# A change to a kernel

A Trainium2 kernel in Tile. Each change is traced through the code before it is run; then its result is given, and at the end why.

## The reference

~~~python
import math
import jax, jax.numpy as jnp
from jax import lax
import numpy as np
D_MODEL = 1024
BATCH = 1
SEQ = 1024
DEPTH = 2
N_MIXERS = 2
Q_BLOCK = 128
EPS = 1e-6
POS_OFFSET_MAX = 4096
MLA_HEADS = 16
MLA_NOPE = 64
MLA_ROPE = 32
MLA_V = 64
MLA_Q_RANK = 384
MLA_KV_RANK = 256
ROPE_BASE = 10000.0
MLA_GATE = MLA_HEADS * MLA_V
MLA_IN = MLA_Q_RANK + MLA_KV_RANK + MLA_ROPE + MLA_GATE
DIFF_HD = 64
DIFF_HEADS = D_MODEL // (2 * DIFF_HD)
DIFF_W = DIFF_HEADS * 2 * DIFF_HD
DIFF_IN = 4 * DIFF_W
N_MLA = (DEPTH + 1) // 2
N_DIFF = DEPTH // 2
kernel_name = "hybrid_mla_diffattn_adaln_encoder"
def rmsnorm(x, g):
    xf = x.astype(jnp.float32)
    y = xf * lax.rsqrt(jnp.mean(xf * xf, axis=-1, keepdims=True) + EPS)
    return (y * g.astype(jnp.float32)).astype(x.dtype)
def blockwise(fn, *arrs):
    b, s = arrs[0].shape[:2]
    nb = s // Q_BLOCK
    blocks = tuple(a.reshape((b, nb, Q_BLOCK) + a.shape[2:]).swapaxes(0, 1) for a in arrs)
    out = lax.map(fn, blocks)
    return out.swapaxes(0, 1).reshape((b, s) + out.shape[3:])
def rope_tables(positions):
    inv = ROPE_BASE ** (-jnp.arange(0, MLA_ROPE, 2, dtype=jnp.float32) / MLA_ROPE)
    ang = positions.astype(jnp.float32)[..., None] * inv
    return jnp.cos(ang), jnp.sin(ang)
def apply_rope(x, cos, sin):
    half = x.shape[-1] // 2
    x1, x2 = x[..., :half], x[..., half:]
    cos = cos.astype(x.dtype)
    sin = sin.astype(x.dtype)
    return jnp.concatenate([x1 * cos - x2 * sin, x1 * sin + x2 * cos], axis=-1)
def mla_mixer(h, positions, w_in, q_norm_g, w_q_up, kv_norm_g, w_kv_up, w_o):
    b, s, _ = h.shape
    proj = h @ w_in
    o1 = MLA_Q_RANK
    o2 = o1 + MLA_KV_RANK
    o3 = o2 + MLA_ROPE
    q_lat, kv_lat, k_rope, gate = proj[..., :o1], proj[..., o1:o2], proj[..., o2:o3], proj[..., o3:]
    q = (rmsnorm(q_lat, q_norm_g) @ w_q_up).reshape(b, s, MLA_HEADS, MLA_NOPE + MLA_ROPE)
    kv = (rmsnorm(kv_lat, kv_norm_g) @ w_kv_up).reshape(b, s, MLA_HEADS, MLA_NOPE + MLA_V)
    k_nope, v = kv[..., :MLA_NOPE], kv[..., MLA_NOPE:]
    cos, sin = rope_tables(positions)
    scale = (MLA_NOPE + MLA_ROPE) ** -0.5
    q_nope = q[..., :MLA_NOPE] * scale
    q_rope = apply_rope(q[..., MLA_NOPE:], cos[:, :, None], sin[:, :, None]) * scale
    k_rope = apply_rope(k_rope, cos, sin)
    def block(args):
        qn, qr = args
        sc = (jnp.einsum('bqhd,bkhd->bhqk', qn, k_nope)
              + jnp.einsum('bqhd,bkd->bhqk', qr, k_rope))
        p = jax.nn.softmax(sc.astype(jnp.float32), axis=-1)
        return jnp.einsum('bhqk,bkhd->bqhd', p.astype(v.dtype), v)
    o = blockwise(block, q_nope, q_rope)
    return (o.reshape(b, s, MLA_GATE) * jax.nn.silu(gate)) @ w_o
def diff_mixer(h, positions, w_in, lq1, lk1, lq2, lk2, head_g, w_o, lambda_init):
    b, s, _ = h.shape
    proj = h @ w_in
    q, k, v, gate = (proj[..., i * DIFF_W:(i + 1) * DIFF_W] for i in range(4))
    q = q.reshape(b, s, DIFF_HEADS, 2, DIFF_HD) * (DIFF_HD ** -0.5)
    k = k.reshape(b, s, DIFF_HEADS, 2, DIFF_HD)
    v = v.reshape(b, s, DIFF_HEADS, 2 * DIFF_HD)
    lam = (jnp.exp(jnp.sum(lq1.astype(jnp.float32) * lk1.astype(jnp.float32)))
           - jnp.exp(jnp.sum(lq2.astype(jnp.float32) * lk2.astype(jnp.float32)))
           + lambda_init)
    slopes = jnp.exp2(-8.0 * jnp.arange(1, DIFF_HEADS + 1, dtype=jnp.float32) / DIFF_HEADS)
    def block(args):
        qb, pb = args
        sc = jnp.einsum('bqhcd,bkhcd->bhcqk', qb, k).astype(jnp.float32)
        dist = jnp.abs(pb[:, :, None] - positions[:, None, :]).astype(jnp.float32)
        bias = -slopes[None, :, None, None, None] * dist[:, None, None]
        p = jax.nn.softmax(sc + bias, axis=-1)
        a = p[:, :, 0] - lam * p[:, :, 1]
        return jnp.einsum('bhqk,bkhd->bqhd', a.astype(v.dtype), v)
    o = blockwise(block, q, positions)
    o = rmsnorm(o, head_g) * (1.0 - lambda_init)
    return (o.reshape(b, s, DIFF_W) * jax.nn.silu(gate)) @ w_o
def setup_inputs(seed: int = 0) -> dict:
    key = jax.random.key(seed)
    ks = jax.random.split(key, 24)
    f32 = jnp.float32
    D = D_MODEL
    def nrm(k, shape, fan_in):
        return jax.random.normal(k, shape, f32) * (fan_in ** -0.5)
    def gain(k, shape):
        return 1.0 + 0.02 * jax.random.normal(k, shape, f32)
    x = jax.random.normal(ks[0], (BATCH, SEQ, D), f32)
    c = jax.random.normal(ks[1], (BATCH, D), f32)
    offs = jax.random.randint(ks[2], (BATCH, 1), 0, POS_OFFSET_MAX, dtype=jnp.int32)
    positions = (offs + jnp.arange(SEQ, dtype=jnp.int32)[None, :]).astype(jnp.int32)
    return {
        "x": x,
        "c": c,
        "positions": positions,
        "ada_w": nrm(ks[3], (DEPTH, D, 3 * D), D),
        "ada_b": 0.02 * jax.random.normal(ks[4], (DEPTH, 3 * D), f32),
        "norm_g": gain(ks[5], (DEPTH, D)),
        "mla_w_in": nrm(ks[6], (N_MLA, D, MLA_IN), D),
        "mla_q_norm_g": gain(ks[7], (N_MLA, MLA_Q_RANK)),
        "mla_w_q_up": nrm(ks[8], (N_MLA, MLA_Q_RANK, MLA_HEADS * (MLA_NOPE + MLA_ROPE)), MLA_Q_RANK),
        "mla_kv_norm_g": gain(ks[9], (N_MLA, MLA_KV_RANK)),
        "mla_w_kv_up": nrm(ks[10], (N_MLA, MLA_KV_RANK, MLA_HEADS * (MLA_NOPE + MLA_V)), MLA_KV_RANK),
        "mla_w_o": nrm(ks[11], (N_MLA, MLA_GATE, D), MLA_GATE),
        "diff_w_in": nrm(ks[12], (N_DIFF, D, DIFF_IN), D),
        "diff_lq1": 0.1 * jax.random.normal(ks[13], (N_DIFF, DIFF_HD), f32),
        "diff_lk1": 0.1 * jax.random.normal(ks[14], (N_DIFF, DIFF_HD), f32),
        "diff_lq2": 0.1 * jax.random.normal(ks[15], (N_DIFF, DIFF_HD), f32),
        "diff_lk2": 0.1 * jax.random.normal(ks[16], (N_DIFF, DIFF_HD), f32),
        "diff_head_g": gain(ks[17], (N_DIFF, 2 * DIFF_HD)),
        "diff_w_o": nrm(ks[18], (N_DIFF, DIFF_W, D), DIFF_W),
        "final_g": gain(ks[19], (D,)),
    }
def reference(x, c, positions, ada_w, ada_b, norm_g,
              mla_w_in, mla_q_norm_g, mla_w_q_up, mla_kv_norm_g, mla_w_kv_up, mla_w_o,
              diff_w_in, diff_lq1, diff_lk1, diff_lq2, diff_lk2, diff_head_g, diff_w_o,
              final_g):
    c_act = jax.nn.silu(c)
    for i in range(DEPTH):
        mod = c_act @ ada_w[i] + ada_b[i]
        shift, scale, gate = mod[:, :D_MODEL], mod[:, D_MODEL:2 * D_MODEL], mod[:, 2 * D_MODEL:]
        h = rmsnorm(x, norm_g[i]) * (1.0 + scale[:, None, :]) + shift[:, None, :]
        j = i // N_MIXERS
        if i % N_MIXERS == 0:
            y = mla_mixer(h, positions, mla_w_in[j], mla_q_norm_g[j], mla_w_q_up[j],
                          mla_kv_norm_g[j], mla_w_kv_up[j], mla_w_o[j])
        else:
            lambda_init = 0.8 - 0.6 * math.exp(-0.3 * i)
            y = diff_mixer(h, positions, diff_w_in[j], diff_lq1[j], diff_lk1[j],
                           diff_lq2[j], diff_lk2[j], diff_head_g[j], diff_w_o[j], lambda_init)
        x = x + gate[:, None, :] * y
    return rmsnorm(x, final_g)
_drawn_inputs = setup_inputs
def setup_inputs(seed=0):
    import zlib
    import numpy as np
    out = dict(_drawn_inputs(seed))
    spreads = {}
    factors = {'ada_b': 2.768,
     'norm_g': 5.533,
     'mla_q_norm_g': 8.0,
     'mla_kv_norm_g': 8.0,
     'diff_lq1': 3.784,
     'diff_lk1': 5.814,
     'diff_lq2': 3.726,
     'diff_lk2': 5.218,
     'diff_head_g': 8.0,
     'final_g': 2.822}
    for name, (base, spread) in spreads.items():
        noise = np.random.default_rng([zlib.crc32(name.encode()), seed]).standard_normal(out[name].shape)
        drawn = base * np.exp(spread * noise) if base else spread * noise
        out[name] = __import__('jax').numpy.asarray(drawn.astype(out[name].dtype))
    for name, factor in factors.items():
        out[name] = (out[name] * factor).astype(out[name].dtype)
    return out
~~~

## The kernel

This version passes the check below. Parts that the changes do not touch are left out, as marked.

~~~python
import math
from contextlib import ExitStack
import concourse.bass as bass
import concourse.tile as tile
from concourse import mybir
from concourse.masks import make_identity
F32 = mybir.dt.float32
F32R = mybir.dt.float32r
I32 = mybir.dt.int32
AF = mybir.ActivationFunctionType
ALU = mybir.AluOpType
AX = mybir.AxisListType
PSUM = bass.MemoryType.PSUM
DRAM = bass.MemoryType.DRAM
P = 128
D = 1024
NT = D // P
EPS = 1e-6
NPAGES = 49
AHEAD = 2
QR, KVR, ROPE = 384, 256, 32
LAT = QR + KVR + ROPE
# ... lines 23 to 25 left out
H1 = 8
# ... lines 27 to 46 left out
def body(tc, x, c, positions, ada_w, ada_b, norm_g, mla_w_in, mla_q_norm_g, mla_w_q_up,
# ... lines 48 to 51 left out
    with ctx:
# ... lines 53 to 55 left out
        psp = ctx.enter_context(tc.tile_pool(name="ps", bufs=2, space=PSUM))
        drp = ctx.enter_context(tc.tile_pool(name="dr", bufs=1, space=DRAM))
# ... lines 58 to 62 left out
        def page(shape=(P, D), dt=F32, name="pg"):
            return pgp.tile(list(shape), dt, tag="pg", name=nm(name))
        def S_():
            return psp.tile([P, 2, 512], F32, tag="S", name=nm("S"))
        def T_():
            return psp.tile([P, 512], F32, tag="T", name=nm("T"))
        def A_():
            return psp.tile([P, 512], F32, tag="A", name=nm("A"))
        def cl(n, tag, bufs=2, dt=F32):
            return col.tile([P, n], dt, tag=tag, bufs=bufs, name=nm(tag))
        def cst(shape, name, dt=F32):
            return const.tile(list(shape), dt, name=name)
        V, A, G, T = nc.vector, nc.scalar, nc.gpsimd, nc.tensor
# ... lines 76 to 83 left out
        def lo(eng, o, i, h):
            (V if eng == "V" else G).tensor_tensor(o, i, f(h), op=ALU.subtract)
        def rsqrt_steps(v, y, t):
            V.tensor_scalar(y.bitcast(I32), v.bitcast(I32), 1, None, op0=ALU.logical_shift_right)
            yield 1
            V.tensor_scalar(y.bitcast(I32), y.bitcast(I32), -1.0, 1597463007.0, op0=ALU.mult, op1=ALU.add)
            yield 1
            for _ in range(3):
# ... lines 92 to 95 left out
                V.scalar_tensor_tensor(y, t, 1.5, y, op0=ALU.add, op1=ALU.mult)
                yield 1
        def rsqrt(v, n):
            y, t = cl(n, f"rsy{n}"), cl(n, f"rst{n}")
            for _ in rsqrt_steps(v, y, t):
                pass
            return y
# ... lines 103 to 108 left out
        class Rows:
# ... lines 110 to 112 left out
            def alloc(self, hf, js=range(4)):
                for j in js:
                    for z in range(2):
                        self.t[z, hf, j] = page((P, 2, 512), F32R, self.name)
# ... lines 117 to 123 left out
        junk = cst([P, D], "junk", mybir.dt.bfloat16)
        G.memset(ones, 1.0)
# ... lines 126 to 143 left out
        def small_columns():
            A.activation(ce, crow, AF.Tanh, scale=0.5)
            V.tensor_scalar(ce, ce, 0.5, 0.5, op0=ALU.mult, op1=ALU.add)
# ... lines 147 to 164 left out
        def row_sums(src):
            ss = cl(4, "ss")
            for j in range(4):
                A.activation(junk, src[j], AF.Square, accum_out=ss[:, j:j + 1])
            return ss
        def norm_scale(src, ss, e):
            ms = cl(4, "ms")
            V.tensor_scalar(ms, ss, 1.0 / D, EPS, op0=ALU.mult, op1=ALU.add)
            r = rsqrt(ms, 4)
            for j in range(4):
                (V if e[j % len(e)] == "V" else G).tensor_scalar(src[j], src[j], r[:, j:j + 1], 1.0, op0=ALU.mult, op1=ALU.mult)
        def transpose4(xn, kt, ps=T_):
# ... lines 177 to 180 left out
        def ada_acc(layer, part):
            def load(k):
                w = page(name="adaw")
                nc.sync.dma_start(w, ada_w[layer, k * P:(k + 1) * P, part * D:(part + 1) * D])
                return w
            ws = []
            for k in range(8 + AHEAD):
                if k < 8:
                    ws.append(load(k))
# ... lines 190 to 193 left out
                elif k > 0:
                    V.scalar_tensor_tensor(acc, ws[k], cT[:, k:k + 1], acc, op0=ALU.mult, op1=ALU.add)
                yield acc if k >= 0 else 1
        def ada_red(acc, red, part):
            for j in range(2):
# ... lines 199 to 201 left out
                V.tensor_reduce(red[:, part, 4 * j:4 * j + 4], tp.rearrange("p (a b) -> p a b", b=P),
                                axis=AX.X, op=ALU.add)
        def ada_cols(layer, accs):
            for part in range(2):
                for acc in ada_acc(layer, part):
                    yield
                accs.append(acc)
        def ada_cols_end(layer, accs, res):
            red = cst([P, 2, 8], f"ada{layer}")
            for part in range(2):
                ada_red(accs[part], red, part)
                yield
            b, a = red[:, 0, :], red[:, 1, :]
            V.tensor_tensor(red.rearrange("p a b -> p (a b)"), red.rearrange("p a b -> p (a b)"), ab[layer], op=ALU.add)
            V.scalar_tensor_tensor(a, a, 1.0, ng[layer], op0=ALU.add, op1=ALU.mult)
            res += [a, b]
        def ada_gate(layer):
            for acc in ada_acc(layer, 2):
                yield
            g = page(name="gate")
            nc.sync.dma_start(g[0:1, :], ada_b[layer:layer + 1, 2 * D:3 * D])
            yield
            V.tensor_tensor(acc[0:1, :], acc[0:1, :], g[0:1, :], op=ALU.add)
            yield
            for j in range(2):
                tp = A_()
                T.matmul(tp, ones, acc[:, j * 512:(j + 1) * 512], start=True, stop=True)
                A.activation(g[:, j * 512:(j + 1) * 512], tp, AF.Copy)
            yield
            nc.sync.dma_start(GD[layer], g)
# ... lines 232 to 235 left out
        def wload(w, c0, n):
            kn = D // n
            raws = []
            for kk in range(8 // kn):
                raw = page((P, kn, n), name="wraw")
                nc.sync.dma_start(raw, w[kk * kn * P:(kk + 1) * kn * P, c0:c0 + n].rearrange("(j p) n -> p j n", p=P))
                raws.append(raw)
            return raws, kn
        def wsplit(raws, kn):
            tiles = []
            for raw in raws:
                shape = (P, kn, D // kn)
# ... lines 248 to 250 left out
                tiles.append((h_, l_))
            return (lambda k, s: tiles[k // kn][0][:, k % kn, s]), (lambda k, s: tiles[k // kn][1][:, k % kn, s])
        def silu_of(ps, o, n):
            e = page(name="sig")[:, 0:n]
            A.activation(e, ps, AF.Tanh, scale=0.5)
            V.tensor_scalar(e, e, 0.5, 0.5, op0=ALU.mult, op1=ALU.add)
# ... lines 257 to 261 left out
        def wo_split(raw, e):
            h_, l_ = page(dt=F32R, name="woh"), page(dt=F32R, name="wol")
            hi(e, h_, raw)
            lo("P", l_, raw, h_)
            return h_, l_
        def o_split(oT, og, hf, k):
            src = og[k][:, hf * 512:(hf + 1) * 512]
            hi("A", oT.half(0, k, hf), src)
            lo("V", oT.half(1, k, hf), src, oT.half(0, k, hf))
        def out_k(ps, st, oT, wo, k, ns=(0, 1)):
            for n in ns:
                cn = slice(n * 512, (n + 1) * 512)
                o = ps[n] if isinstance(ps, tuple) else ps[:, n]
                T.matmul(o, oT.tile(0, k, st), wo[k][0][:, cn], start=k == 0, stop=False)
                T.matmul(o, oT.tile(0, k, st), wo[k][1][:, cn], start=False, stop=False)
                T.matmul(o, oT.tile(1, k, st), wo[k][0][:, cn], start=False, stop=k == 7)
        def out_mm(ps, st, oT, wo, ks):
            for n in range(2):
                for k in ks:
                    out_k(ps, st, oT, wo, k, (n,))
        def project_out(st, oT, wo, gate, res, o, ps=None):
            if ps is None:
                ps = S_()
                out_mm(ps, st, oT, wo, range(8))
            if isinstance(ps, tuple):
                for n in range(2):
                    sl = slice(n * 512, (n + 1) * 512)
                    V.tensor_tensor(o[:, sl], ps[n], gate[:, sl], op=ALU.mult)
            else:
                V.tensor_tensor(o, ps.rearrange("p a b -> p (a b)"), gate, op=ALU.mult)
            G.tensor_tensor(o, o, res, op=ALU.add)
        def pump(g, n=1):
            for _ in range(n):
                if next(g, 0) == 0:
                    return
        NL = LAT // 2
        ab1, GD = [], drp.tile([2, P, D], F32, name="GD")
        wlp = []
        def wlat(k, n, z):
            u = (k * 2 + n) * 2 + z
            if u // 3 == len(wlp):
                wlp.append(page((P, 3, NL), F32R, "wlp"))
# ... lines 304 to 315 left out
        def ada_load(c):
            ws = []
            for kk in range(2):
                for part in (0, 1):
                    w = page((P, 4, 256), name="adaw")
                    nc.sync.dma_start(w, ada_w[0, kk * 512:(kk + 1) * 512, part * D + c * 256:part * D + (c + 1) * 256]
                                      .rearrange("(j p) n -> p j n", p=P))
                    ws.append(w)
            return ws
        def wlat_load(c, ws):
            for kt in (2 * c, 2 * c + 1):
                w = page((P, 2, NL), name="wlat")
                nc.sync.dma_start(w.rearrange("p a b -> p (a b)"), mla_w_in[0, kt * P:(kt + 1) * P, 0:LAT])
                ws.append(w)
            return ws
        def ada_sums(c, ws):
            acc = accs[c] = page((P, 2, 256), name="acc")
            for k in range(8):
                for part in (0, 1):
                    w, a = ws[2 * (k // 4) + part][:, k % 4], acc[:, part]
                    if k == 0:
                        V.tensor_scalar(a, w, cT[:, 0:1], None, op0=ALU.mult)
                    else:
                        V.scalar_tensor_tensor(a, w, cT[:, k:k + 1], a, op0=ALU.mult, op1=ALU.add)
# ... lines 340 to 351 left out
        def ada_columns(c, tp):
            cs = slice(2 * c, 2 * c + 2)
            V.tensor_reduce(ab0[:, :, cs], tp.rearrange("p (q a b) -> p q a b", q=2, b=P), axis=AX.X, op=ALU.add)
            V.tensor_tensor(ab0[:, :, cs], ab0[:, :, cs], ab[0].rearrange("p (a b) -> p a b", b=8)[:, :, cs], op=ALU.add)
            V.scalar_tensor_tensor(ab0[:, 1, cs], ab0[:, 1, cs], 1.0, ng[0][:, cs], op0=ALU.add, op1=ALU.mult)
        def h0_tiles(c):
            for hf in range(2):
                hT.alloc(hf, (c,))
# ... lines 360 to 368 left out
        def xload(st):
            t = page(name="x")
            nc.sync.dma_start(t, x[0, st * P:(st + 1) * P, :])
            xt.append(t)
        with tc.manual_schedule(engines=MAN):
# ... lines 374 to 380 left out
            ss = [row_sums(xt[4 * hf:4 * hf + 4]) for hf in range(2)]
            norm_scale(xt[0:4], ss[0], "VP")
            for hf in range(2):
                for kt in range(8):
                    o, tp = xnT[kt][:, hf * 512:(hf + 1) * 512], transpose4(xt[4 * hf:4 * hf + 4], kt, A_ if kt & 2 else T_)
# ... lines 386 to 389 left out
                    if hf == 0 and kt == 3:
                        norm_scale(xt[4:8], ss[1], "VP")
# ... lines 392 to 394 left out
            acc3 += [S_(), S_(), (A_(), A_())]
            for c_ in range(4):
                if c_ + 2 < 4:
                    ws.append(wlat_load(c_ + 2, ada_load(c_ + 2)))
                sums = ada_sums(c_ + 1, ws[c_ + 1]) if c_ < 3 else iter(())
                pump(sums, 1)
                ada_columns(c_, tp)
                lat_weights(c_, ws[c_])
                for fn in h0_tiles(c_):
                    pump(sums, 2)
                    fn()
                pump(sums, 9)
# ... lines 407 to 412 left out
        for i, v in enumerate(INV_FREQ):
            G.memset(inv[:, i:i + 1], v)
# ... lines 415 to 417 left out
        for i, off in enumerate((0.25, 0.0)):
            kk, r = tr[:, 3], tr[:, 1 + i]
            V.tensor_scalar(kk, ang, 0.5 / math.pi, off, op0=ALU.mult, op1=ALU.add)
            V.tensor_scalar(kk, kk, ROUND, None, op0=ALU.add)
            V.tensor_scalar(kk, kk, ROUND, None, op0=ALU.subtract)
            src = ang
            for p in two_pi_parts():
                V.scalar_tensor_tensor(r, kk, -p, src, op0=ALU.mult, op1=ALU.add)
                src = r
            if off:
                V.tensor_scalar(r, r, 0.5 * math.pi, None, op0=ALU.add)
            V.tensor_scalar(r, r, 3.1415925, -3.1415925, op0=ALU.min, op1=ALU.max)
            A.activation(r, r, AF.Sin)
            trig.append(r)
        cosA, sinA = trig
        latH, latL, Kh, Kl, lats = [], [], [], [], {}
        def latents(st):
            if st // 4 not in lats:
                lats[st // 4] = [None] * 4, cl(4, "ssq"), cl(4, "ssk"), cl(128, "krs").rearrange("p (a b) -> p a b", b=32)
# ... lines 437 to 440 left out
            else:
                ps = S_()
# ... lines 443 to 449 left out
            A.activation(junk[:, 0:QR], t[:, 0:QR], AF.Square, accum_out=sq[:, j:j + 1])
            A.activation(junk[:, 0:KVR], t[:, QR:QR + KVR], AF.Square, accum_out=sk[:, j:j + 1])
            lat[j] = t
            x1, x2 = t[:, QR + KVR:QR + KVR + 16], t[:, QR + KVR + 16:LAT]
            cc, sn = cosA[:, st], sinA[:, st]
            tmp = cl(64, "krt")
            G.tensor_tensor(tmp[:, 0:16], x1, cc, op=ALU.mult)
            G.tensor_tensor(tmp[:, 16:32], x2, sn, op=ALU.mult)
            G.tensor_tensor(tmp[:, 32:48], x1, sn, op=ALU.mult)
            G.tensor_tensor(tmp[:, 48:64], x2, cc, op=ALU.mult)
            G.tensor_tensor(krs[:, j, 0:16], tmp[:, 0:16], tmp[:, 16:32], op=ALU.subtract)
            G.tensor_tensor(krs[:, j, 16:32], tmp[:, 32:48], tmp[:, 48:64], op=ALU.add)
        def lat_norm(hf):
            lat, sq, sk, krs = lats[hf]
            ms = cl(8, "msl")
            V.tensor_scalar(ms[:, 0:4], sq, 1.0 / QR, EPS, op0=ALU.mult, op1=ALU.add)
            V.tensor_scalar(ms[:, 4:8], sk, 1.0 / KVR, EPS, op0=ALU.mult, op1=ALU.add)
            r = rsqrt(ms, 8)
            for j in range(4):
                G.tensor_scalar(lat[j][:, 0:QR], lat[j][:, 0:QR], r[:, j:j + 1], 1.0, op0=ALU.mult, op1=ALU.mult)
                G.tensor_scalar(lat[j][:, QR:QR + KVR], lat[j][:, QR:QR + KVR], r[:, 4 + j:5 + j], 1.0, op0=ALU.mult, op1=ALU.mult)
            sl = slice(hf * 512, (hf + 1) * 512)
            for i in range(5):
                tp = transpose4(lat, i, A_ if i % 2 else T_)
                if hf == 0:
                    latH.append(page(dt=F32R, name="latH"))
                    latL.append(page(dt=F32R, name="latL"))
# ... lines 477 to 482 left out
            if hf == 0:
                Kh.append(page((QK0, D), F32R, "Kh"))
                Kl.append(page((QK0, D), F32R, "Kl"))
            hi("A", Kh[0][NOPE:QK0, sl], tp[0:ROPE, :])
            V.tensor_tensor(Kl[0][NOPE:QK0, sl], tp[0:ROPE, :], f(Kh[0][NOPE:QK0, sl]), op=ALU.subtract)
        og = {}
        OGD = drp.tile([8, P, D], F32, name="OGD")
        def gate_load(m):
            og[m] = page(name="og")
            nc.sync.dma_start(og[m], OGD[m])
        def gate_tile(w):
# ... lines 494 to 496 left out
            ps = S_()
# ... lines 498 to 500 left out
            silu_of(ps.rearrange("p a b -> p (a b)"), o, D)
            return o
        def trig_rep():
            reps = []
            for src in (cosA, sinA):
# ... lines 506 to 508 left out
                reps.append(rep)
            return reps
        def trig_T(reps):
            res = []
            for rep in reps:
                dst = page(name="trigT")
                for hf in range(2):
                    tp = A_() if hf else T_()
# ... lines 517 to 519 left out
                res.append(dst)
            return res
        RD = drp.tile([2, H0, ROPE, D], F32R, name="RD")
        def rope_load(g):
            raws = []
            for pr in range(4):
# ... lines 526 to 529 left out
                raws.append(raw)
            return raws
        def rope_split(raws):
            rwh, rwl = page((P, 3, 2, 8, 16), F32R, "rwh"), page((P, 3, 2, 8, 16), F32R, "rwl")
            for pr, raw in enumerate(raws):
# ... lines 535 to 541 left out
        def rope_half(g, w, hf):
            sl = slice(hf * 512, (hf + 1) * 512)
            px = []
            for X in range(2):
                ps = A_()
                mm3(ps, range(3), lambda k: w[0](k, X), lambda k: w[1](k, X),
                    lambda k: latH[k][:, sl], lambda k: latL[k][:, sl])
                px.append(ps)
# ... lines 550 to 555 left out
            G.tensor_tensor(m[:, 0], m[:, 0], m2[:, 0], op=ALU.subtract)
            G.tensor_tensor(m[:, 1], m[:, 1], m2[:, 1], op=ALU.add)
# ... lines 558 to 578 left out
        def v_rows(qd, s2, psum=A_):
# ... lines 580 to 615 left out
        def q_half(pr, qw, hf, psum=A_):
# ... lines 617 to 619 left out
            for i in range(2):
                h = 2 * pr + i
                q = Qt[h, hf] = page((QK0, 2, 512), F32R, "Q")
# ... lines 623 to 629 left out
        def k_half(pr, kw, hf, psum=A_):
# ... lines 631 to 652 left out
        class Unit0:
            def __init__(self, u):
                self.h, self.qt = divmod(u, 8)
            def scores(self):
# ... lines 657 to 659 left out
                self.ps = S_()
# ... lines 661 to 665 left out
            def maximum(self):
                self.m = cl(1, "m", 4)
                V.tensor_reduce(self.m, self.ps, axis=AX.XY, op=ALU.max, negate=True)
            def softmax(self):
                l = cl(1, "l", 4)
                p = self.p = page(name="p")
                A.activation(p.rearrange("p (a b) -> p a b", b=512), self.ps, AF.Exp, bias=self.m, accum_out=l)
                V.reciprocal(l, l)
                G.tensor_scalar(p, p, l, 1.0, op0=ALU.mult, op1=ALU.mult)
# ... lines 675 to 686 left out
        def pv0(h, ch):
            v = Vt[h]
            ps = A_()[:, 0:256]
# ... lines 690 to 693 left out
        def out0(h, qc, ps):
# ... lines 695 to 697 left out
            t = cl(256, "ot")
            A.activation(t[r, :], ps[ro, :], AF.Copy)
            V.tensor_tensor(t[r, :], ps[r, :], t[r, :], op=ALU.add)
            G.tensor_tensor(og[h // 2][r, sl], t[r, :], og[h // 2][r, sl], op=ALU.mult)
        fill = {}
        def at(step, fn):
            fill.setdefault(step, []).append(fn)
        W0 = {}
        for pr in range(1, H0 // 2):
            b = 16 * (pr - 1)
            at(b + 12, lambda pr=pr: gate_load(pr))
            at(b + 3, lambda pr=pr: W0.update({pr: qk_load(pr)}))
            at(b + 5, lambda pr=pr: W0.update({pr: qk_split(*W0[pr])}))
            for i, (which, hf) in enumerate((("k", 0), ("k", 1), ("q", 0), ("q", 1))):
                if which == "k":
                    at(b + 7 + 2 * i, lambda pr=pr, hf=hf: k_half(pr, W0[pr][1], hf))
                else:
                    at(b + 7 + 2 * i, lambda pr=pr, hf=hf: q_half(pr, W0[pr][0], hf))
        for qd in range(1, H0 // 4):
            b = 32 * qd - 16
            at(b - 3, lambda qd=qd: Vw.update({qd: v_load(qd)}))
            at(b - 1, lambda qd=qd: Vw.update({qd: v_split(Vw[qd])}))
            for i, s in enumerate((1, 3, 5, 15)):
                at(b + s, lambda qd=qd, i=i: v_rows(qd, i))
        gload = lambda m: wload(mla_w_in[0], LAT + m * P, P) if m < 8 else None
        raws = [gload(0)]
        DD = drp.tile([8, P, D], F32, name="DD")
        def key_rows_load():
            krow = page(dt=I32, name="krow")
            nc.sync.dma_start(krow, positions[0:1, :].to_broadcast([P, D]))
# ... lines 728 to 736 left out
        def dist_tile(qt, kph, kpl):
            d = page(name="dist")
            V.tensor_scalar(d, kph, posT[:, 8 + qt:9 + qt], 65536.0, op0=ALU.subtract, op1=ALU.mult)
            V.scalar_tensor_tensor(d, kpl, posT[:, 16 + qt:17 + qt], d, op0=ALU.subtract, op1=ALU.add)
# ... lines 741 to 746 left out
        def lambda_row(lp):
# ... lines 748 to 750 left out
            V.tensor_reduce(lsum, ltmp, axis=AX.X, op=ALU.add)
# ... lines 752 to 756 left out
            V.tensor_scalar(nlam1, nlam1, -LINIT, None, op0=ALU.add)
            yield nlam1
        for st in range(5):
            latents(st)
        w = wsplit(*raws[0])
        raws.append(gload(1))
# ... lines 763 to 768 left out
        def ada_all():
            yield from ada_cols(1, accs1)
            yield from ada_gate(0)
        ada = ada_all()
        rw, qraws, stores = None, None, []
        for m in range(8):
            if m == 6:
                qw, kw = qk_split(*qkw)
                Vw[0] = v_split(vw)
            raws.append(gload(m + 2))
            if m in (0, 3):
                qraws = rope_load(m // 3)
            pump(ada, 2)
            for fn in stores:
                fn()
            stores = []
            wn = wsplit(*raws[m + 1]) if m + 1 < 8 else None
            o = gate_tile(w)
            stores.append(lambda m=m, o=o: nc.sync.dma_start(OGD[m], o))
            pump(ada, 3)
            w = wn
            if m == 1:
                lat_norm(1)
                cosT, sinT = trig_T(reps)
            if m in (1, 4):
                rw = rope_split(qraws)
            elif m in (2, 3, 5, 6):
                g, hf = divmod(m - 2 - (m > 4), 2)
                stores.append(lambda t=rope_half(g, rw, hf): rope_store(*t))
            if m == 4:
                vw, qkw = v_load(0), qk_load(0)
            if m == 6:
                for i in (1, 2):
                    Kh.append(page((QK0, D), F32R, "Kh"))
                    Kl.append(page((QK0, D), F32R, "Kl"))
# ... lines 804 to 808 left out
                    q_half(0, qw, hf)
        for fn in stores:
            fn()
        gate_load(0)
        for i in range(4):
            v_rows(0, i, T_ if i % 2 else A_)
        NU = 8 * H0
        units = [Unit0(u) for u in range(NU)]
        chunks = [Chunk() for _ in range(NU // 2)]
        wo, wor, oT = [], [], Rows("oT")
        once = {}
        at(NU - 2, lambda: once.update(gate=row_load(GD[0])))
        at(24, lambda: once.update(lp=lambda_row(lambda_load())))
        for i in range(3):
            at(27 + 2 * i, lambda: once.update(lam=next(once["lp"])))
        at(58, lambda: once.update(rows=key_rows_load()))
        at(60, lambda: once.update(keys=key_rows(*once["rows"])))
        for i in range(8):
            at(62 + 4 * i, lambda i=i: once.update(d=dist_tile(i, *once["keys"])))
            at(63 + 4 * i, lambda: A.activation(once["d"], once["d"], AF.Abs))
            at(64 + 4 * i, lambda i=i: nc.sync.dma_start(DD[i], once["d"]))
        ada1 = ada_cols_end(1, accs1, ab1)
        for i in (26, 28, 30):
            at(i, lambda: pump(ada1))
        for k in range(8):
            at(NU - 16 + 2 * k, lambda k=k: wor.append(wo_load(mla_w_o[0], k)))
            at(NU - 15 + 2 * k, lambda k=k: wo.append(wo_split(wor[k], "A")))
        at(NU - 4, lambda: oT.alloc(0))
        for k in range(7):
            at(NU - 4 + k // 2, lambda k=k: o_split(oT, og, 0, k))
        part = []
        with tc.manual_schedule(engines=MAN):
            for u in range(-2, NU + 2):
                if u + 2 < NU:
                    units[u + 2].scores()
                if 0 <= u + 1 < NU:
                    units[u + 1].softmax()
                if u == NU:
                    part.append(S_())
                    out_mm(part[0], 0, oT, wo, range(7))
# ... lines 849 to 852 left out
                if 0 <= u < NU:
                    tps = chunks[u // 2].transposes(units[u])
                if u + 2 < NU:
                    units[u + 2].maximum()
                if 0 <= u < NU:
# ... lines 858 to 863 left out
        X1 = drp.tile([D, D], F32, name="X1")
        OD = drp.tile([H1, P, D], F32, name="OD")
        hT = Rows("hT")
        def res_tile(src, st):
            t = page(name="res")
            nc.sync.dma_start(t, src[st * P:(st + 1) * P, :])
            return t
        def out_rows0(st, res):
            o = page(name="x1")
            if st == 0:
                out_mm(part[0], 0, oT, wo, (7,))
            project_out(st, oT, wo, once["gate"], res, o, part[0] if st == 0 else None)
            nc.sync.dma_start(X1[st * P:(st + 1) * P, :], o)
            return o
        def h1_half(xn, hf):
            hT.alloc(hf)
# ... lines 880 to 889 left out
        heads = [Head(h) for h in range(H1)]
        COLS = {"Q": 0, "K": D, "V": 2 * D, "G": 3 * D}
        def block_load(kind, h):
            raw = page((P, 8, P), name="wblk")
            c0 = COLS[kind] + h * P
            nc.sync.dma_start(raw, diff_w_in[0, :, c0:c0 + P].rearrange("(j p) n -> p j n", p=P))
            return raw
# ... lines 897 to 947 left out
        def g_done(hd, hf, ps):
            if hf == 0:
                hd.g = page(name="GT")
            g = hd.g[:, hf * 512:(hf + 1) * 512]
            A.activation(g, ps, AF.Tanh, scale=0.5)
            yield
            V.tensor_scalar(g, g, 0.5, 0.5, op0=ALU.mult, op1=ALU.add)
            V.scalar_tensor_tensor(g, ps, hg, g, op0=ALU.mult, op1=ALU.mult)
        DONE = {"Q": q_done, "K": k_done, "V": v_done, "G": g_done}
        o_split(oT, og, 0, 7)
        res = res_tile(x[0], 0)
        x1 = []
        oT.alloc(1)
        gg = ada_gate(1)
        for st in range(4):
            rn = res_tile(x[0], st + 1)
            x1.append(out_rows0(st, res))
            res = rn
            pump(gg, 2)
            for k in (2 * st, 2 * st + 1):
                o_split(oT, og, 1, k)
        nlam = cst([P, 1], "nlam")
        tp = T_()
        T.matmul(tp[:, 0:1], ones[0:1, :], once["lam"], start=True, stop=True)
        V.tensor_copy(nlam, tp[:, 0:1])
        xn = x1
        norm_rows(xn, "P")
        x1 = []
        FIRST = ["K", "Q"]
        raws, wb = [], []
        for st in range(4, 8):
            rn = res_tile(x[0], st + 1) if st < 7 else None
            if 4 < st < 7:
                raws.append(block_load(FIRST[st - 5], 0))
            if st > 5:
                wb.append(block_split(raws[st - 6]))
            x1.append(out_rows0(st, res))
            res = rn
            pump(gg, 2)
            if st == 4:
                h1_half(xn, 0)
        xn = x1
        norm_rows(xn, "P")
        raws = {0: block_load("V", 0), 1: block_load("G", 0)}
        for hf in range(2):
            for i, kind in enumerate(FIRST):
                ps = S_()[:, 0]
                block_mm(ps, wb[i], hf, range(8))
                for _ in DONE[kind](heads[0], hf, ps):
                    pass
                if hf == 0 and i == 1:
                    h1_half(xn, 1)
        pump(gg, 99)
        class Unit1:
            def __init__(self, u):
                self.u = u
                self.h, self.qt = divmod(u, 8)
                self.ps, self.p, self.m = [None] * 2, [None] * 2, [None] * 2
            def scores(self, c_):
                hd = heads[self.h]
                q, k = hd.qq[self.qt // 4], hd.kk[c_]
                sl = slice((self.qt % 4) * P, (self.qt % 4 + 1) * P)
                r = slice(c_ * 64, (c_ + 1) * 64)
                ps = self.ps[c_] = S_()
# ... lines 1012 to 1015 left out
            def maximum(self, c_):
                m = self.m[c_] = cl(1, "m1", 6)
                p = self.p[c_] = page(name="p")
                V.tensor_tensor_reduce(out=p, in0=self.ps[c_].rearrange("p a b -> p (a b)"), in1=dist[self.u],
                                       op0=ALU.subtract, op1=ALU.max, scale=1.0, scalar=-3.0e38, accum_out=m)
                V.tensor_scalar(m, m, -(2.0 ** -(self.h + 1)), None, op0=ALU.mult)
            def exp(self, c_):
                p = self.p[c_]
                if c_ == 1:
                    self.l1 = cl(1, "l1", 4)
                A.activation(p, p, AF.Exp, bias=self.m[c_], scale=2.0 ** -(self.h + 1),
                             accum_out=L0[self.h][:, self.qt:self.qt + 1] if c_ == 0 else self.l1)
# ... lines 1028 to 1030 left out
            def combine(self):
                p0, p1 = self.p
                G.tensor_scalar(p1, p1, self.l1, 1.0, op0=ALU.mult, op1=ALU.mult)
                G.tensor_tensor(p0, p0, p1, op=ALU.add)
# ... lines 1035 to 1041 left out
        def out1(h, qc, t):
# ... lines 1043 to 1046 left out
            for j in range(2):
                qt = 2 * qc + j
                A.activation(junk[:, 0:P], tp[:, j * P:(j + 1) * P], AF.Square, accum_out=SS[h][:, qt:qt + 1])
        def finish1(h):
            ss, l0, o = SS[h], L0[h], O1[h]
            ms, t, y = cl(8, "oms"), cl(8, "ort"), cl(8, "ory")
            V.tensor_tensor(ms, l0, l0, op=ALU.mult)
            yield 1
            V.tensor_scalar(ss, ss, 1.0 / P, None, op0=ALU.mult)
            yield 1
            V.scalar_tensor_tensor(ms, ms, EPS, ss, op0=ALU.mult, op1=ALU.add)
# ... lines 1058 to 1063 left out
        def finish1b(h):
# ... lines 1065 to 1070 left out
                V.tensor_tensor(g[:, sl], tp, g[:, sl], op=ALU.mult)
            if h < 6:
                nc.sync.dma_start(OD[h], g)
            else:
                og[h] = g
        og, O1, SS, L0, dist = {}, {}, {}, {}, {}
        wo, wor, oT = [], [], Rows("oT")
        NU = 8 * H1
        units = [Unit1(u) for u in range(NU)]
        chunks = [Chunk() for _ in range(NU // 2)]
        blocks = [("V", 0)]
        for h in range(H1):
            blocks.append(("G", h))
            if h + 1 < H1:
                blocks += [("K", h + 1), ("Q", h + 1), ("V", h + 1)]
        NB = len(blocks)
        def dist_load(u):
            if u < NU:
                dist[u] = page(name="dist")
                nc.sync.dma_start(dist[u], DD[u % 8])
        wb = {0: block_split(raws[0])}
        for u in range(2):
            dist_load(u)
        LATE = 2 * NB - 1
        starts = {u: [u + 1] if u < LATE else [u + 2] for u in range(-1, NU + 1)}
        starts[LATE].insert(0, LATE + 1)
        with tc.manual_schedule(engines=MAN):
            fin = iter(())
            pend, turn, outs = iter(()), None, None
            for u in range(-1, NU + 1):
                nxs = [units[v] for v in starts[u] if v < NU]
                for nx in nxs:
                    dist_load(nx.u + 2)
                b, hf = divmod(u + 1, 2)
                if hf == 1 and b + 2 < NB:
                    raws[b + 2] = block_load(*blocks[b + 2])
                for nx in nxs:
                    if nx.qt == 0:
                        O1[nx.h], SS[nx.h], L0[nx.h] = page((P, 8, P), name="o"), cl(8, "oss", 3), cl(8, "l0", 3)
# ... lines 1110 to 1112 left out
                next(pend, 0)
                if outs:
                    t = cl(256, "ot")
                    A.activation(t, outs[2][:, 0:256], AF.Copy)
                for nx in nxs[:1]:
                    nx.maximum(0)
                    nx.exp(0)
                cur = 0 <= u < NU
                if cur:
                    tps = chunks[u // 2].transposes(units[u])
                for nx in nxs[:1]:
                    nx.maximum(1)
                    nx.exp(1)
                    nx.ratio()
                    nx.combine()
                if cur:
                    chunks[u // 2].split(units[u], tps)
                for nx in nxs[1:]:
                    nx.scores(0)
                    nx.scores(1)
                    for c_ in range(2):
                        nx.maximum(c_)
                        nx.exp(c_)
                    nx.ratio()
                    nx.combine()
                next(pend, 0)
                blk = b < NB
                if blk:
                    kind, h = blocks[b]
                    ps = A_()
                    block_mm(ps, wb[b], hf, range(8))
                if turn:
                    v_turn(*turn)
                    turn = None
                if outs:
                    out1(outs[0], outs[1], t)
                    outs = None
                pump(fin, 4)
                if cur and u % 8 == 6 and u > 8:
                    pump(fin, 99)
                    finish1b(u // 8 - 1)
                if blk:
                    pend = DONE[kind](heads[h], hf, ps)
                    if kind == "V":
                        turn = heads[h], hf
                    if hf == 0 and b + 1 < NB:
                        wb[b + 1] = block_split(raws[b + 1])
                if cur and u % 2 == 1:
                    acc = A_()
                    pv1(acc, u // 8, chunks[u // 2])
                    outs = u // 8, (u // 2) % 4, acc
                if u >= 8 and u % 8 == 0:
                    fin = finish1(u // 8 - 1)
                if LATE <= u < LATE + 4:
                    for k in (2 * (u - LATE), 2 * (u - LATE) + 1):
                        wor.append(wo_load(diff_w_o[0], k))
                    if u > LATE:
                        for k in (2 * (u - LATE) - 2, 2 * (u - LATE) - 1):
                            og[k] = page(name="og")
                            nc.sync.dma_start(og[k], OD[k])
                if LATE + 2 <= u < LATE + 4:
                    wo.append(wo_split(wor[u - LATE - 2], "A"))
        oT.alloc(0)
        fg = page(name="fg")
        nc.sync.dma_start(fg, final_g.unsqueeze(0).to_broadcast([P, D]))
        part = [S_(), S_(), (A_(), A_())]
        for k in range(8):
            if k == 4:
                for _ in fin:
                    pass
                finish1b(7)
            if k > 1:
                wo.append(wo_split(wor[k], "A"))
            o_split(oT, og, 0, k)
            for st in range(3):
                out_k(part[st], st, oT, wo, k)
        oT.alloc(1)
        for k in range(8):
            o_split(oT, og, 1, k)
        gate = row_load(GD[1])
        res = res_tile(X1, 0)
        for st in range(8):
            rn = res_tile(X1, st + 1) if st < 7 else None
            o = page(name="x2")
            if st < 7:
                project_out(st, oT, wo, gate, res, o, part[st] if st < 3 else None)
                res = rn
                ss = cl(1, "fss")
                A.activation(junk, o, AF.Square, accum_out=ss)
                V.tensor_scalar(ss, ss, 1.0 / D, EPS, op0=ALU.mult, op1=ALU.add)
                r = rsqrt(ss, 1)
                V.scalar_tensor_tensor(o, o, r, fg, op0=ALU.mult, op1=ALU.mult)
                nc.sync.dma_start(out[0, st * P:(st + 1) * P, :], o)
        ps, ss = (A_(), A_()), cl(2, "fs2")
        for n in range(2):
            sl = slice(n * 512, (n + 1) * 512)
            for k in range(8):
                out_k(ps, 7, oT, wo, k, (n,))
            V.tensor_tensor(o[:, sl], ps[n], gate[:, sl], op=ALU.mult)
            V.tensor_tensor(o[:, sl], o[:, sl], res[:, sl], op=ALU.add)
            A.activation(junk[:, sl], o[:, sl], AF.Square, accum_out=ss[:, n:n + 1])
            (G if n == 0 else V).tensor_tensor(o[:, sl], o[:, sl], fg[:, sl], op=ALU.mult)
        V.tensor_tensor(ss[:, 0:1], ss[:, 0:1], ss[:, 1:2], op=ALU.add)
        V.tensor_scalar(ss[:, 0:1], ss[:, 0:1], 1.0 / D, EPS, op0=ALU.mult, op1=ALU.add)
        r = rsqrt(ss[:, 0:1], 1)
        A.activation(o[:, 0:512], o[:, 0:512], AF.Copy, scale=r)
        V.tensor_scalar(o[:, 512:D], o[:, 512:D], r, None, op0=ALU.mult)
        for n in range(2):
# ... lines 1221 to 1223 left out
def kernel(**inputs):
# ... lines 1225 to 1231 left out
    for name in INS:
        a = np.ascontiguousarray(inputs[name])
        arrays[f"in_{name}_dram"] = a
        args.append(nc.dram_tensor(f"in_{name}_dram", a.shape, mybir.dt.from_np(a.dtype), kind="ExternalInput").ap())
    args.append(nc.dram_tensor("out_0_dram", (1,1024,1024), mybir.dt.float32, kind="ExternalOutput").ap())
# ... lines 1237 to 1240 left out
~~~

## The check

Each version is built for the chip and then run in the instruction-level simulator with its race detector on. The run must end, and the outputs must be finite and agree with the reference within bounds. A version can fail by a data race, a semaphore race, a deadlock, NaN or inf, wrong values, a read of memory that it has not written, or a refusal by the build. The simulator fills memory that was never written with NaN and refuses most reads of bytes that still belong to an earlier tile. Tile gives a tile its slot at its first write; tiles of one tag take their slots in the order in which the code first writes them, while other ready work may be reordered; a deadlock over slots is found when the kernel is built. The race detector takes semaphore waits and drains, with what follows from them, as order. Queue order serves between TensorE's matmuls and transposes, except in the row-tile case below; on another engine it does not order a compute instruction's write after an earlier compute instruction's read, whatever the distance. It also counts as data races, when nothing orders them, two engines on one PSUM bank and 32-partition quadrant, reads included; two matmuls from different row tiles of one tiling mode into one bank and quadrant; and two Pool instructions in which different Q7 cores both read or both write the same 16 partitions, the cores being counted from each operand's start partition. A wait on an engine's compute instruction covers its earlier compute instructions. Most reads of SBUF or PSUM bytes last written under another tensor's name are refused, padding included.

## Change 1, to the kernel above

~~~diff
--- before.py
+++ after.py
@@ -785,7 +785,7 @@
             wn = wsplit(*raws[m + 1]) if m + 1 < 8 else None
             o = gate_tile(w)
             stores.append(lambda m=m, o=o: nc.sync.dma_start(OGD[m], o))
-            pump(ada, 3)
+            pump(ada, 2)
             w = wn
             if m == 1:
                 lat_norm(1)
~~~

### Trace

1. The diff has one hunk, in the `for m in range(8)` loop. The second pump, `pump(ada, 3)`, becomes `pump(ada, 2)`. The first, `pump(ada, 2)`, stays. No shape, index, tag or engine is altered directly. What moves is how far the generator `ada` runs. Its work touches `pg` pages ("adaw", the accumulators, "gate"), one `A_()` PSUM tile per half, `accs1`, and the DRAM tile `GD`.

2. Budget. `pump(g, n)` calls `next(g, 0)` up to n times and stops early only on a 0. The bare `yield` statements give None, and None is not 0, so each pump spends its full n. Before: 8 × (2 + 3) = 40 calls. After: 8 × (2 + 2) = 32 calls.

3. Demand of one `ada_acc`. `for k in range(8 + AHEAD)` with `AHEAD = 2` runs 10 trips, and `yield acc if k >= 0 else 1` closes each trip. Four lines between the load and `elif k > 0` are left out. The test `k >= 0` makes sense only if `k` is lowered by `AHEAD` there. Trip 0 loads `ws[0]` and yields 1, trip 2 starts the accumulator, trip 9 adds `ws[7]`. That is 10 yields per part.

4. Demand of `ada_all`. `ada_cols(1, accs1)` has two parts of 10 yields: calls 1 to 20. Call 21 appends the second accumulator and enters `ada_gate(0)`. Its ten `ada_acc` yields take calls 21 to 30. Call 31 creates `g` and issues `nc.sync.dma_start(g[0:1, :], ada_b[...])`. Call 32 runs `V.tensor_tensor(acc[0:1, :], acc[0:1, :], g[0:1, :], op=ALU.add)`. Call 33 runs the two `T.matmul(tp, ones, acc...)` and the ScalarE copies into `g`. Call 34 runs `nc.sync.dma_start(GD[layer], g)` and ends the generator.

5. Run by trips. Before the change, m = 0 spends calls 1 to 5, m = 3 spends 16 to 20, and m = 6 spends 31 to 35, so call 34 falls in m = 6. After the change, m = 0 spends 1 to 4, m = 4 spends 17 to 20, m = 5 spends 21 to 24, and m = 7 spends 29 to 32. The loop ends with `ada` suspended after the bias add. Calls 33 and 34 are not made by it.

6. Is `accs1` still complete for `ada_cols_end(1, accs1, ab1)`? The first accumulator is appended on call 11 (m = 2) and the second on call 21 (m = 5). The consumer is pumped at fill steps 26, 28 and 30, after the loop. This is closed by call 21 being within 32.

7. Does anything later finish `ada`? The printed code after the loop flushes `stores`, calls `gate_load(0)` and `v_rows`, and later pumps `ada1`, `gg` and `fin`. `gg = ada_gate(1)` is a separate generator and gets `pump(gg, 99)`; it writes `GD[1]` only. No printed line names `ada` again. The left-out lines inside the m == 6 region and the unit loop cannot be inspected; nothing printed suggests a drain in them.

8. Who reads the missing bytes? `at(NU - 2, lambda: once.update(gate=row_load(GD[0])))` registers a load of `GD[0]` at step NU − 2 of the MLA units. `GD` is `drp.tile([2, P, D], F32, name="GD")`, a DRAM tile. Its only visible writer is the last line of `ada_gate`. With layer 0 stopped at call 32, `GD[0]` has no writer, and `GD[1]` is written only after this read and in the other half.

9. Could another value stand in? `project_out(st, oT, wo, once["gate"], res, o, ...)` multiplies the attention output by this row for all eight row tiles. A stale page is not substituted; the load's source itself is unwritten. Were the load let through, the NaN fill would reach `X1` and the output. The read of unwritten memory comes before that.

10. Slots. Pages of the suspended generator have no further instruction, so their last recorded accesses bound them. The slower pace keeps a "adaw" page or two across more trips, with the same lookahead of two. No cycle of waits follows from the printed lines. Fewer `A_()` requests occur.

11. Weighing: the certain fault is two missing generator steps, 32 calls against 34 needed, which leave `GD[0]` unwritten before `row_load(GD[0])`. It does not depend on schedule. NaN in the output would be only its consequence. The forecast is a refused read of memory never written.

Verdict before the run: it reads memory that it has not written, or goes out of bounds (chance of passing: 4 in 100).

### Result

The version produced NaN or inf.

~~~text
NonfiniteError: GD_84 has 131072 nan elements, 100%
~~~

## Trying a fix

Step 8 of the trace found it: `GD[0]` has no writer when `row_load(GD[0])` reads it. The message's `GD_84` is `GD`, and its 131072 elements are the 128 × 1024 of one layer, all NaN. The repair has to supply calls 33 and 34.

~~~diff
--- before.py
+++ after.py
@@ -810,4 +810,5 @@
         for fn in stores:
             fn()
+        pump(ada, 99)
         gate_load(0)
         for i in range(4):
~~~

The drain resumes `ada` after the loop: call 33 broadcasts the biased row into `g`, call 34 stores `GD[0]`, and the remaining budget meets an exhausted generator. The reader at `NU - 2` comes much later. The new risk is space: `acc` and `g` hold two of the 49 pages slightly longer, beside the Q, K and V pages, and two more `A_()` tiles precede `v_rows`. Nothing printed after the last pump takes another page, so a deadlock is unlikely. Chance of passing: 88 in 100.

The patched version passed the check.

The run confirms that `GD[0]` is written before its read and that the page budget holds; the patched version was not run on a chip. The patch cures the fault and keeps the change. "Nothing printed after the last pump takes another page" is false: `gate_load(0)` takes one directly after the drain. Nor does "the remaining budget" meet "an exhausted generator": `pump` returns on the 0 from call 34. And call 33 does more than broadcast "the biased row": the matmuls of `ones` with `acc` over all partitions add the partial sums of the 128 partitions, the bias being in row 0, and put the total on every partition.

## Why change 1 failed

The deciding rule comes from the code: a generator's last statement runs only if the calls it gets reach it. `pump` resumes `ada` at most `n` times, whether or not that finishes it, and in the failing version no printed line drained the rest. Before the change a budget of 40 calls covered the 34, and the store came in trip m = 6. The NaN fill of unwritten memory made the gap visible. A chip would be harmed too: the code multiplies the attention output by whatever that DRAM holds. Not run.

The trace in hindsight. The cause was forecast correctly; the form of the report was not. Steps 4, 5 and 8 decided it: 34 calls needed, 32 given, and a store in trip m = 6 before the change recount correctly. One detail of step 5 does not: before the change m = 6 ended with call 34, because `pump` returns on the 0, so call 35 was not made there. For the same reason "each pump spends its full n" in step 2 is false once the generator ends, and its 40 is a budget and not a count of calls made. Step 11 and the verdict miss in one point, "a refused read of memory never written": the result is classed as NaN or inf, and the message is a `NonfiniteError` on `GD` data itself. Step 3 leaned on four left-out lines for how `k` is lowered, but the count of ten yields does not depend on how it is lowered, as long as those lines hold no `yield` or `continue` of their own. Step 7 left open a drain of `ada` in hidden lines; the fully NaN layer settles that none finished it before `GD[0]` was read, and the patched version, which adds that drain, passed.

To carry over. When a change lowers how often a generator is pumped, count the calls it needs to its last statement against the calls it now gets, and check whether anything drains the rest before its output is read.
